# A change to a kernel

A Trainium2 kernel in raw Bass. Each change is traced through the code before it is run; then its result is given, and at the end why.

## The inputs

From the reference program:

~~~python
D_MODEL = 1024
BATCH = 1
SEQ = 256
DEPTH = 2
N_MIXERS = 2
N_POOL_LAYERS = (DEPTH + 1) // 2
N_ATTN_LAYERS = DEPTH // 2
POOL_WINDOWS = (2, 4, 8, 16)
N_POOL_GROUPS = len(POOL_WINDOWS)
POOL_GROUP_DIM = D_MODEL // N_POOL_GROUPS
HEAD_DIM = 64
N_Q_HEADS = D_MODEL // HEAD_DIM
N_KV_HEADS = 4
GQA_GROUP = N_Q_HEADS // N_KV_HEADS
WINDOW = 128
BLOCK = 128
ROPE_THETA = 500000.0
ROT_DIM = HEAD_DIM // 4
D_FF = 2816
LN_EPS = 1e-5
DEEPNORM_ALPHA = (2 * DEPTH) ** 0.25
DEEPNORM_BETA = (8 * DEPTH) ** -0.25
NEG_INF = -1e30
kernel_name = "hybrid_pool_swa_sink_macaron_deepnorm"
_drawn_inputs = setup_inputs
def setup_inputs(seed: int = 0) -> dict:
    key = jax.random.key(seed)
    ks = jax.random.split(key, 16)
    f32 = jnp.float32
    D, F = D_MODEL, D_FF
    QKV = (N_Q_HEADS + 2 * N_KV_HEADS) * HEAD_DIM
    x = jax.random.normal(ks[0], (BATCH, SEQ, D), f32)
    offs = jax.random.randint(ks[1], (BATCH, 1), 0, 1024, dtype=jnp.int32)
    positions = jnp.arange(SEQ, dtype=jnp.int32)[None, :] + offs
    ln_g = 1.0 + 0.02 * jax.random.normal(ks[2], (DEPTH, 3, D), f32)
    ln_b = 0.02 * jax.random.normal(ks[3], (DEPTH, 3, D), f32)
    ffn_w_gate = jax.random.normal(ks[4], (DEPTH, 2, D, F), f32) * D ** -0.5
    ffn_w_up = jax.random.normal(ks[5], (DEPTH, 2, D, F), f32) * D ** -0.5
    ffn_w_down = jax.random.normal(ks[6], (DEPTH, 2, F, D), f32) * (F ** -0.5 * DEEPNORM_BETA)
    pool_w = jax.random.normal(ks[7], (N_POOL_LAYERS, N_POOL_GROUPS, POOL_GROUP_DIM, POOL_GROUP_DIM), f32) * (POOL_GROUP_DIM ** -0.5 * DEEPNORM_BETA)
    pool_b = 0.01 * jax.random.normal(ks[8], (N_POOL_LAYERS, D), f32)
    pool_scale = 1.0 + 0.1 * jax.random.normal(ks[9], (N_POOL_LAYERS, D), f32)
    attn_w_qkv = jax.random.normal(ks[10], (N_ATTN_LAYERS, D, QKV), f32) * D ** -0.5
    attn_b_qkv = 0.01 * jax.random.normal(ks[11], (N_ATTN_LAYERS, QKV), f32)
    attn_sinks = 0.5 * jax.random.normal(ks[12], (N_ATTN_LAYERS, N_Q_HEADS), f32)
    attn_w_o = jax.random.normal(ks[13], (N_ATTN_LAYERS, N_Q_HEADS * HEAD_DIM, D), f32) * ((N_Q_HEADS * HEAD_DIM) ** -0.5 * DEEPNORM_BETA)
    attn_b_o = 0.01 * jax.random.normal(ks[14], (N_ATTN_LAYERS, D), f32)
    return {"x": x, "positions": positions, "ln_g": ln_g, "ln_b": ln_b,
            "ffn_w_gate": ffn_w_gate, "ffn_w_up": ffn_w_up, "ffn_w_down": ffn_w_down,
            "pool_w": pool_w, "pool_b": pool_b, "pool_scale": pool_scale,
            "attn_w_qkv": attn_w_qkv, "attn_b_qkv": attn_b_qkv, "attn_sinks": attn_sinks,
            "attn_w_o": attn_w_o, "attn_b_o": attn_b_o}
def setup_inputs(seed=0):
    import zlib
    import numpy as np
    out = dict(_drawn_inputs(seed))
    spreads = {}
    factors = {'pool_b': 8.0, 'attn_b_qkv': 8.0, 'attn_sinks': 8.0, 'attn_b_o': 8.0}
    for name, (base, spread) in spreads.items():
        noise = np.random.default_rng([zlib.crc32(name.encode()), seed]).standard_normal(out[name].shape)
        drawn = base * np.exp(spread * noise) if base else spread * noise
        out[name] = __import__('jax').numpy.asarray(drawn.astype(out[name].dtype))
    for name, factor in factors.items():
        out[name] = (out[name] * factor).astype(out[name].dtype)
    return out
~~~

## The kernel

This version passes the check below. Parts that the changes do not touch are left out, as marked.

~~~python
import math
from contextlib import ExitStack
import numpy as np
import concourse.bass as bass
from concourse import mybir
P = 128
D = 1024
S = 256
F = 2816
KT = D // P
TT = S // P
UNITS = F // P
# ... lines 13 to 23 left out
SCALE = HD ** -0.5
# ... lines 25 to 27 left out
POOL_UNITS = 2
WO_UNITS = 8
RAW_UNITS = 2
G0 = [0, UNITS, 2 * UNITS, 3 * UNITS + QKV_UNITS]
D0 = [0, UNITS + POOL_UNITS, 2 * UNITS + POOL_UNITS, 3 * UNITS + POOL_UNITS + WO_UNITS]
G_QKV = 3 * UNITS
D_POOL = UNITS
D_WO = 3 * UNITS + POOL_UNITS
# ... lines 36 to 38 left out
D_SLOTS = 4
T_EVENT = {1: 1, 2: 2, 3: 3, 4: 4}
FFN_NORM = [0, 2, 3, 5]
FFN_EVENT = [0, 1, 2, 4]
QKV_EVENT = 3
def trunk_kernel(nc, x, positions, ln_g, ln_b, w_gate, w_up, w_down, pool_w, pool_b, pool_scale,
# ... lines 45 to 51 left out
    with ExitStack() as ctx:
        def sb(name, shape, dt=f32):
            return ctx.enter_context(nc.sbuf_tensor(name, shape, dt))
        def sem(name):
            return ctx.enter_context(nc.semaphore(name))
        raw_g = sb("raw_g", [P, 2, 2, 2048])
        raw_d = sb("raw_d", [P, 2, 2, 1024])
# ... lines 59 to 62 left out
        xT_hi = sb("xT_hi", [P, KT, S], f32r)
        xT_lo = sb("xT_lo", [P, KT, S], f32r)
        hT_hi = sb("hT_hi", [P, D_SLOTS, S], f32r)
        hT_lo = sb("hT_lo", [P, D_SLOTS, S], f32r)
        xn = sb("xn", [P, TT, D])
        ax = sb("ax", [P, TT, D])
        xf = sb("xf", [P, TT, KT, P])
# ... lines 70 to 72 left out
        aux = sb("aux", [P, 2560])
        cst = sb("cst", [P, 4, P])
        lnT = sb("lnT", [P, 2, 6, KT])
        lnrow = ax[0:6 * KT, 1, 0:2 * P].rearrange("p (a c) -> p a c", a=2)
        stats = sb("stats", [P, 2, 6])
        mv = sb("mv", [P, 2, 2])
        rstd = sb("rstd", [P, 2, 2])
        mhalf = sb("mhalf", [P, 1])
        pos_i = sb("pos_i", [P, TT], i32)
        ang = sb("ang", [P, 8, TT, HALF])
        invf = sb("invf", [P, HALF])
        rot = sb("rot", [P, TT, 3, HALF])
        sinkb = sb("sinkb", [P, NQ])
        sm = sb("sm", [P, 2, 6, 4])
# ... lines 87 to 93 stand in the diff
        pT = [gb[:, i, :].rearrange("p (b h q) -> p b h q", b=2, h=4) for i in range(2)]
        ps = ctx.enter_context(nc.psum_tensor("ps", [P, 8, 512], f32))
        ACC = [[ps[:, 2 * t + h, :] for h in range(2)] for t in range(TT)]
        WORK = 4
        g_in = [sem("g_in0"), sem("g_in1")]
        d_in = [sem("d_in0"), sem("d_in1")]
        g_hi_done = sem("g_hi_done")
        g_lo_done = sem("g_lo_done")
        d_hi_done = sem("d_hi_done")
        d_lo_done = sem("d_lo_done")
        d_scaled = sem("d_scaled")
        g_used = sem("g_used")
        d_used = sem("d_used")
# ... lines 107 to 110 left out
        acc_done = sem("acc_done")
        stat_done = sem("stat_done")
        var_done = sem("var_done")
# ... lines 114 to 120 stand in the diff
        u_done = sem("u_done")
        u_hi_done = sem("u_hi_done")
        u_lo_done = sem("u_lo_done")
        axb_done = sem("axb_done")
        bs_done = sem("bs_done")
        x_in = [sem("x_in0"), sem("x_in1")]
# ... lines 127 to 129 left out
        aux_in = sem("aux_in")
# ... lines 131 to 133 left out
        lnT_done = sem("lnT_done")
# ... lines 135 to 158 left out
        def after(eng, s, value):
            if not isinstance(value, int) or value > 0:
                eng.wait_ge(s, value)
        def raw_unit(G, half):
            c = raw_g[:, (G // 2) % 2, half, :].rearrange("p (k f) -> p k f", k=KT)
            return c[:, :, (G % 2) * P:(G % 2 + 1) * P]
        def raw_qkv(G, half):
            return raw_g[:, (G // 2) % 2, G % 2, half * 1024:(half + 1) * 1024].rearrange("p (k f) -> p k f", k=KT)
        def g_half(buf, X, half):
# ... lines 168 to 178 stand in the diff
        @block.sync
        def _(sp):
            gate_v = w_gate.rearrange("l i (k p) f -> (l i) p k f", p=P)
# ... lines 182 to 186 left out
            def load_ffn(f, c, it):
                C, E = G0[f] // 2 + c, D0[f] // 2 + c
                if c == 2:
                    sp.wait_ge(g_used, G0[f] + RAW_UNITS)
# ... lines 191 to 198 left out
                for m in range(2):
                    sp.dma_start(raw_d[:, E % 2, m, :], down_v[f, :, bass.ds(2 * c + m + 4 * it, 1), :].rearrange("p a d -> p (a d)")).then_inc(d_in[E % 2], 16)
            def load_d(E, srcs):
                after(sp, d_lo_done, 2 * (E - 1))
                for m, src in enumerate(srcs):
                    dst = raw_d[:, E % 2, m, :]
                    sp.dma_start(dst.rearrange("p (g d) -> p g d", g=4) if len(src.shape) == 3 else dst, src).then_inc(d_in[E % 2], 16)
            sp.dma_start(cst[:, :, :], masks.rearrange("m p q -> p m q")).then_inc(cst_in, 16)
            for t in range(TT):
                sp.dma_start(xn[:, t, :], x[0, t * P:(t + 1) * P, :]).then_inc(x_in[t], 16)
            for f in range(FFNS):
# ... lines 210 to 216 left out
                if f == 2:
                    for i, j in enumerate((2, 0, 1)):
                        C = G_QKV // 2 + i
# ... lines 220 to 227 left out
            for t in range(TT):
                for h in range(2):
                    sp.wait_ge(y_done, 2 * t + h + 1)
                    sp.dma_start(out[0, t * P:(t + 1) * P, 512 * h:512 * (h + 1)], xn[:, t, 512 * h:512 * (h + 1)]).then_inc(out_done, 16)
            sp.wait_ge(out_done, 64)
        @block.gpsimd
        def _(gp):
            gp.dma_start(band[:, :, :], bands.rearrange("g p c -> p g c")).then_inc(band_in, 16)
            for j in range(HALF):
                gp.memset(invf[:, j:j + 1], float(np.float32(THETA) ** np.float32(-2.0 * j / ROT)))
            gp.memset(mhalf[:, :], -0.5).then_inc(consts, 1)
            gp.memset(kT[:, :, :, :], 0.0).then_inc(kz_done, 1)
            gp.dma_start(aux[:, 0:D], pool_scale[0:1, :].to_broadcast([P, D])).then_inc(aux_in, 16)
            gp.dma_start(aux[:, D:2 * D], pool_b[0:1, :].to_broadcast([P, D])).then_inc(aux_in, 16)
            gp.wait_ge(aux_in, 32)
            gp.tensor_tensor(aux[:, D:2 * D], aux[:, D:2 * D], aux[:, 0:D], ALU.mult).then_inc(bs_done, 1)
            for n in range(6):
                if n > 0:
                    gp.wait_ge(ax_done, 2 * n + 2)
                if n == 4:
# ... lines 248 to 266 stand in the diff
                if n == 3:
                    gp.wait_ge(aux_in, 64)
                    for t in range(TT):
                        gp.wait_ge(ax_done, 2 * (n + 1) + t + 1)
                        gp.tensor_tensor(ax[:, t, :], ax[:, t, :], aux[:, 1536:2560], ALU.add).then_inc(axb_done, 1)
        def attention_act(act, g_split, d_split):
            def wo_split(k):
                d_split(D_WO + k)
            def transposed(chunk):
                for t in range(TT):
                    act.wait_ge(qkT_ps, 2 * chunk + t + 1)
                    bank = ps[:, WORK + 2 + t, :].rearrange("p (a s) -> p a s", a=4)
                    if chunk == 0:
# ... lines 280 to 282 left out
                        act.activation(kT[HD:P, :, 1, t * P:(t + 1) * P], bank[HD:P], ACT.Copy).then_inc(qkT_done, 1)
                    else:
                        act.activation(qT[:, 4 * chunk - 4:4 * chunk, t * P:(t + 1) * P], bank, ACT.Copy).then_inc(qkT_done, 1)
            def diag(i):
                g, n = TASKS[i]
                if n == 1:
                    act.wait_ge(s_done, i + 1)
                    after(act, pT_ps, i - 1)
                    act.activation(sc[i % 2][:, :, :], two_banks[:, :, P:2 * P], ACT.Copy).then_inc(diag_done, 1)
            def exps(i):
                act.wait_ge(m_done, i + 1)
                for h in range(4):
                    act.activation(sc[i % 2][:, h, :], sc[i % 2][:, h, :], ACT.Exp, bias=sm[:, i % 2, 1, h:h + 1],
                                   scale=SCALE, accum_out=sm[:, i % 2, 3, h:h + 1])
                act.activation(sm[:, i % 2, 4, :], sm[:, i % 2, 2, :], ACT.Exp).then_inc(e_done, 1)
            def pT_copy(i):
                if TASKS[i][1] == 0:
                    act.wait_ge(pT_ps, i + 1)
                    act.activation(pT[i % 2][:, 1], ps[:, WORK + 2, :].rearrange("p (h q) -> p h q", h=4), ACT.Copy).then_inc(pT_a, 1)
            def o_hi(i):
                g, n = TASKS[i]
                act.wait_ge(oT_ps, i + 1)
                bank = ps[:, WORK + 3, :].rearrange("p (a e q) -> p a e q", a=2, e=2)
                act.activation(xT_hi[0:HD, 2 * g:2 * g + 2, n * P:(n + 1) * P], bank[0:HD, :, 0, :], ACT.Copy)
                act.activation(xT_hi[HD:P, 2 * g:2 * g + 2, n * P:(n + 1) * P], bank[HD:P, :, 1, :], ACT.Copy).then_inc(oT_hi_done, 1)
            act.wait_ge(qkv_sb, 1)
            act.activation(kd[:, :, :, 1, :], kd[:, :, :, 0, :], ACT.Copy)
            act.activation(vd[:, :, :, 1, :], vd[:, :, :, 0, :], ACT.Copy).then_inc(dup_done, 1)
# ... lines 311 to 321 left out
            for i in range(len(TASKS)):
# ... lines 323 to 326 left out
                pT_copy(i)
                if i + 1 < len(TASKS):
                    exps(i + 1)
# ... lines 330 to 337 stand in the diff
                X, G, src = split_unit(f, u)
                act.wait_ge(g_in[(G // 2) % 2], 32 * (G // 4 + 1) + 32 * it)
                after(act, g_used, (G0[f] + u - 3 if f is not None and u < 4 else G - 1) + 4 * it)
                for half in range(2):
                    act.activation(g_half(g_hi, X, half), src(G, half), ACT.Copy).then_inc(g_hi_done, 1)
            def d_split(E, it=0):
                act.wait_ge(d_in[(E // 2) % 2], 32 * (E // 4 + 1) + 32 * it)
                after(act, d_used, E - D_SLOTS + 1 + 4 * it)
                act.activation(d_hi[:, E % D_SLOTS, :], raw_d[:, (E // 2) % 2, E % 2, :], ACT.Copy).then_inc(d_hi_done, 1)
            def silu_of(f, u, it=0):
                act.wait_ge(g_used, G0[f] + u + 1 + 4 * it)
                act.activation(silu[:, u % 2, :], ps[:, WORK + u % 2, 0:S], ACT.Silu).then_inc(silu_done, 1)
            def h_hi_of(f, u, it=0):
                act.wait_ge(hf_done, UNITS * f + u + 1 + 4 * it)
# ... lines 352 to 383 stand in the diff
                    for u in range(4, 8):
                        unit(f, u, it)
# ... lines 386 to 404 stand in the diff
            turn, parts = 2.0 * math.pi, []
            for i in range(4):
                grid = 2.0 ** (9 + 11 * i)
                part = math.floor(turn * grid) / grid if i < 3 else float(np.float32(turn))
                parts.append(part)
# ... lines 410 to 412 left out
            link(dve.tensor_copy(ang[:, 7, :, 0], pos_i[:, :]))
# ... lines 414 to 431 left out
        def attention_dve(dve, link, note, g_split, d_split):
# ... lines 433 to 459 left out
            def scores(i):
                g, n = TASKS[i]
                s = sc[i % 2]
                if n == 0:
                    dve.wait_ge(s_done, i + 1)
                    after(dve, pT_ps, i - 1)
                    ins = dve.tensor_tensor(s[:, :, :], ps[:, WORK, :].rearrange("p (h j) -> p h j", h=4),
                                            cst[:, 1:2, :].to_broadcast([P, 4, P]), ALU.add)
                else:
                    dve.wait_ge(diag_done, g + 1)
                    ins = dve.copy_predicated(s[:, :, :], cst[:, 2:3, :].bitcast(i32).to_broadcast([P, 4, P]), two_banks[:, :, 0:P])
# ... lines 471 to 477 left out
                dve.tensor_scalar(st[:, 1, :], st[:, 5, :], -1.0, None, ALU.mult).then_inc(m_done, 1)
            def probabilities(i):
# ... lines 480 to 483 left out
                dve.tensor_tensor(sc[i % 2][:, :, :], sc[i % 2][:, :, :], st[:, 0, :].rearrange("p (h a) -> p h a", a=1).to_broadcast([P, 4, P]), ALU.mult).then_inc(p_done, 1)
            def pT_masked(i):
                if TASKS[i][1] == 1:
# ... lines 487 to 489 left out
                    dve.tensor_tensor(pT[i % 2][:, 0], src, prevT[:, :, :].to_broadcast([P, 4, P]), ALU.mult).then_inc(pT_v, 1)
            def o_lo(i):
                g, n = TASKS[i]
                dve.wait_ge(oT_hi_done, i + 1)
                bank = ps[:, WORK + 3, :].rearrange("p (a e q) -> p a e q", a=2, e=2)
# ... lines 495 to 498 left out
            dve.wait_ge(aux_in, 64)
# ... lines 500 to 509 left out
            d_split(D_WO + 3)
            scores(0)
            for i in range(len(TASKS)):
# ... lines 513 to 515 left out
                pT_masked(i)
                if i == 0:
                    chunk(2)
# ... lines 519 to 526 stand in the diff
            def note(ins):
                count[0] += 1
                ins.then_inc(order, 1)
                return count[0]
            def link(ins):
                dve.wait_ge(order, note(ins))
            def g_split(f, u, it=0):
                X, G, src = split_unit(f, u)
                for half in range(2):
                    dve.wait_ge(g_hi_done, 2 * X + half + 1 + 8 * it)
                    dve.tensor_tensor(g_half(g_lo, X, half), src(G, half), g_half(g_hi, X, half).bitcast(f32), ALU.subtract).then_inc(g_lo_done, 1)
            def d_split(E, it=0):
                dve.wait_ge(d_hi_done, E + 1 + 4 * it)
                dve.tensor_tensor(d_lo[:, E % D_SLOTS, :], raw_d[:, (E // 2) % 2, E % 2, :], d_hi[:, E % D_SLOTS, :].bitcast(f32), ALU.subtract).then_inc(d_lo_done, 1)
            def h_of(f, u, it=0):
                dve.wait_ge(silu_done, UNITS * f + u + 1 + 4 * it)
                dve.tensor_tensor(hf[:, u % 2, :], silu[:, u % 2, :], ps[:, WORK + u % 2, S:2 * S], ALU.mult).then_inc(hf_done, 1)
            def h_lo_of(f, u, it=0):
                dve.wait_ge(h_hi_done, UNITS * f + u + 1 + 4 * it)
                slot = (D0[f] + u) % D_SLOTS
# ... lines 547 to 584 stand in the diff
                    at = slice(4 * q, 4 * q + 4), slice(t * P, (t + 1) * P)
                    dve.tensor_tensor(xT_lo[:, at[0], at[1]], xf[:, t, at[0], :], xT_hi[:, at[0], at[1]].bitcast(f32),
                                      ALU.subtract).then_inc(x_lo_done, 1)
# ... lines 588 to 596 stand in the diff
            dve.tensor_copy(lnT[:, :, :, :].rearrange("p a n k -> p (a n k)"), ps[:, 7, 0:96]).then_inc(lnT_done, 1)
            for t in range(TT):
                channel_major(0, t)
# ... lines 600 to 612 stand in the diff
                    for u in range(4, 8):
# ... lines 614 to 692 stand in the diff
                        k, E = 2 * g + j, D_POOL + j
                        if t == 0:
                            pe.wait_ge(u_lo_done, g + 1)
                            if g == 0:
                                pe.wait_ge(d_lo_done, E + 1)
                        tok = slice(t * P, (t + 1) * P)
# ... lines 699 to 705 stand in the diff
            def qkv(c, half, t, used=False):
                X = X_QKV + 2 * c + half
                bank = ps[:, (2 * c + t) % 4, :]
# ... lines 709 to 715 left out
                for j in range(4):
                    w_hi, w_lo = (b[:, X % G_SLOTS, 512 * j:512 * (j + 1)] for b in (g_hi, g_lo))
                    k = 4 * half + j
                    x_hi, x_lo = xT_hi[:, k, tok], xT_lo[:, k, tok]
                    ins = pe.matmul(bank, x_hi, w_hi, start=k == 0, stop=False)
                    if j == 0 and used:
                        ins.then_inc(g_used, 1)
                    pe.matmul(bank, x_hi, w_lo, start=False, stop=False)
                    last = pe.matmul(bank, x_lo, w_hi, start=False, stop=k == KT - 1)
                return last
# ... lines 726 to 732 stand in the diff
                if c == 2:
                    pe.wait_ge(oT_lo_done, 1)
                for t in range(TT):
                    for j in range(4):
                        src = kd[:, t, j, :, :].rearrange("p e d -> p (e d)") if c == 0 else xn[:, t, 512 * (c - 1) + P * j:512 * (c - 1) + P * (j + 1)]
                        last = pe.transpose(ps[:, WORK + 2 + t, P * j:P * (j + 1)], src, ident)
                    last.then_inc(qkT_ps, 1)
            def scores(i):
                g, n = TASKS[i]
                if i == 0:
                    pe.wait_ge(qkT_done, 4)
                    pe.wait_ge(hf_done, 3 * UNITS)
# ... lines 745 to 760 left out
            def values(i):
                g, n = TASKS[i]
                pe.wait_ge(pT_a if n == 0 else pT_v, g + 1)
                after(pe, oT_lo_done, i)
                o = ps[:, WORK + 3, :]
                own = pT[i % 2][:, 1].rearrange("p h q -> p (h q)")
                prev = pT[i % 2][:, 0].rearrange("p h q -> p (h q)")
                v = [vd[:, t, g, :, :].rearrange("p e d -> p (e d)") for t in range(TT)]
# ... lines 769 to 786 stand in the diff
            qkv(0, 1, 0).then_inc(qkv_done, 1)
            qkv(0, 0, 1).then_inc(g_used, 1)
            qkv(0, 1, 1).then_inc(qkv_done, 1)
# ... lines 790 to 801 left out
            for i in range(len(TASKS)):
# ... lines 803 to 808 left out
                probs_T(i)
                if i >= 2:
# ... lines 811 to 819 stand in the diff
            def three(out_, l_hi, l_lo, r_hi, r_lo, start, stop):
                pe.matmul(out_, l_hi, r_hi, start=start, stop=False)
                pe.matmul(out_, l_hi, r_lo, start=False, stop=False)
                return pe.matmul(out_, l_lo, r_hi, start=False, stop=stop)
            def gate_up_raw(f, u, t):
                e, G = FFN_EVENT[f], G0[f] + u
                if u == 0 and t == 0:
                    pe.wait_ge(g_in[(G // 2) % 2], 32 * (G // 4 + 1))
# ... lines 828 to 834 stand in the diff
                    last.then_inc(g_used, 1)
            def gate_up(f, u, it=0):
                X = X0[f] + u
                pe.wait_ge(g_lo_done, 2 * X + 2 + 8 * it)
                pe.wait_ge(hf_done, UNITS * f + u - 1 + 4 * it)
                for m in range(2):
                    for k in range(KT):
                        if u == RAW_UNITS and m == 0 and k == 0:
                            pe.wait_ge(x_lo_done, 4 * FFN_EVENT[f] + 4)
                        w_hi, w_lo = g_half(g_hi, X, m)[:, k, :], g_half(g_lo, X, m)[:, k, :]
                        last = three(ps[:, WORK + u % 2, m * S:(m + 1) * S], w_hi, w_lo,
                                     xT_hi[:, k, :], xT_lo[:, k, :], k == 0, k == KT - 1)
                last.then_inc(g_used, 1)
            def down(E, l_hi, l_lo, ts, first, final, it=0):
                if ts[0] == 0:
                    pe.wait_ge(d_lo_done, E + 1 + 4 * it)
                for t in ts:
                    for h in range(2):
# ... lines 853 to 874 stand in the diff
                            last.then_inc(d_used, used)
                    last.then_inc(tr_done, 1)
            pe.wait_ge(cst_in, 16)
            pe.wait_ge(small_in, 64)
            for a in range(2):
                last = pe.transpose(ps[:, 7, 48 * a:48 * (a + 1)], lnrow[:, a, :], ident[0:48, 0:48])
            last.then_inc(lnT_ps, 1)
            pe.wait_ge(lnT_done, 1)
            for f in range(FFNS):
# ... lines 884 to 891 left out
                with pe.Fori(0, (UNITS - 6) // 4) as it:
                    for u in range(2, 6):
                        gate_up(f, u, it)
                        ffn_down(f, u - 1, it=it)
                last_u = UNITS - 4
                gate_up(f, last_u)
                ffn_down(f, last_u - 1)
                gate_up(f, last_u + 1)
                ffn_down(f, last_u, (0,))
                gate_up(f, last_u + 2)
                ffn_down(f, last_u + 1, (0,))
# ... lines 903 to 912 stand in the diff
                    attention_pe(pe, three, down, transposes)
_INS = ["x", "positions", "ln_g", "ln_b", "ffn_w_gate", "ffn_w_up", "ffn_w_down", "pool_w", "pool_b", "pool_scale",
        "attn_w_qkv", "attn_b_qkv", "attn_sinks", "attn_w_o", "attn_b_o"]
def pool_bands():
    full = np.zeros((4, S, S), np.float64)
    for g, win in enumerate(WINDOWS):
        for s in range(S):
            lo = max(s + 1 - win, 0)
# ... lines 921 to 927 stand in the diff
    return np.stack([eye, (j > q) * NEG, j > q, j >= q]).astype(np.float32)
def kernel(**inputs):
# ... lines 930 to 934 left out
    for name, a in named:
        a = np.ascontiguousarray(a)
        arrays[f"in_{name}"] = a
        args.append(nc.dram_tensor(f"in_{name}", a.shape, mybir.dt.from_np(a.dtype), kind="ExternalInput").ap())
    args.append(nc.dram_tensor("out_y", (1, S, D), mybir.dt.float32, kind="ExternalOutput").ap())
# ... lines 940 to 942 left out
~~~

## The check

Each version is built for the chip and then run in the instruction-level simulator with its race detector on. The run must end, and the outputs must be finite and agree with the reference within bounds. A version can fail by a data race, a semaphore race, a deadlock, NaN or inf, wrong values, a read of memory that it has not written, or a refusal by the build. The simulator fills memory that was never written with NaN and refuses most reads of bytes that still belong to an earlier tile. The race detector takes semaphore waits and drains, with what follows from them, as order. Queue order serves between TensorE's matmuls and transposes, except in the row-tile case below; on another engine it does not order a compute instruction's write after an earlier compute instruction's read, whatever the distance. It also counts as data races, when nothing orders them, two engines on one PSUM bank and 32-partition quadrant, reads included; two matmuls from different row tiles of one tiling mode into one bank and quadrant; and two Pool instructions in which different Q7 cores both read or both write the same 16 partitions, the cores being counted from each operand's start partition. A wait on an engine's compute instruction covers its earlier compute instructions. Most reads of SBUF or PSUM bytes last written under another tensor's name are refused, padding included.

## Change 1, to the kernel above

~~~diff
--- before.py
+++ after.py
@@ -87,7 +87,7 @@
         vd = sb("vd", [P, TT, NKV, 2, HD])
         qT = sb("qT", [P, KT, S])
         kT = sb("kT", [P, NKV, 2, S])
-        band = qT[:, :, :].rearrange("p k s -> p (k s)")[:, 0:4 * 272].rearrange("p (g c) -> p g c", g=4)
+        band = qT[:, :, :].rearrange("p k s -> p (k s)")[:, 0:4 * 384].rearrange("p (g c) -> p g c", g=4)
         kd = xf[:, 0].rearrange("p k s -> p (k s)").rearrange("p (t g e d) -> p t g e d", t=TT, g=NKV, e=2)
         sc = [silu[:, :, :].rearrange("p a s -> p (a s)").rearrange("p (h j) -> p h j", h=4),
               hf[:, :, :].rearrange("p a s -> p (a s)").rearrange("p (h j) -> p h j", h=4)]
@@ -114,7 +114,8 @@
         rstd_done = sem("rstd_done")
         xn_done = sem("xn_done")
         tr_done = sem("tr_done")
-        xf_done = sem("xf_done")
+        xf_lo_done = sem("xf_lo_done")
+        xf_up_done = sem("xf_up_done")
         x_hi_done = sem("x_hi_done")
         x_lo_done = sem("x_lo_done")
         ax_done = sem("ax_done")
@@ -168,11 +169,8 @@
             return buf[:, X % G_SLOTS, half * 1024:(half + 1) * 1024].rearrange("p (k f) -> p k f", k=KT)
         def split_unit(f, u):
             return (X_QKV + u, G_QKV + u, raw_qkv) if f is None else (X0[f] + u, G0[f] + u, raw_unit)
-        def ahead(f, u):
-            if u + 2 < UNITS:
-                return f, u + 2
-            return None if f == 3 else (None, u + 2 - UNITS) if f == 2 else (f + 1, u + 2 - UNITS + RAW_UNITS)
         two_banks = ps[:, WORK:WORK + 2, :].rearrange("p b (h j) -> p (b h) j", h=2)
+        axb = xf[:, :, :, :].rearrange("p t k s -> p t (k s)")
         rtmp = xf[:, 1, 0:2, :].rearrange("p a (h j) -> p a h j", h=8)
         prevT = xf[:, 1, 2:3, :]
         block = ctx.enter_context(nc.Block())
@@ -248,19 +246,23 @@
                     gp.wait_ge(oT_ps, len(TASKS))
                 gp.dma_start(gb[:, 0, :], ln_g[n // 3, n % 3:n % 3 + 1, :].to_broadcast([P, D])).then_inc(gb_in, 16)
                 gp.dma_start(gb[:, 1, :], ln_b[n // 3, n % 3:n % 3 + 1, :].to_broadcast([P, D])).then_inc(gb_in, 16)
+                if n == 0:
+                    for k in range(POOL_UNITS):
+                        raw = raw_d[:, (D_POOL // 2) % 2, k, :]
+                        if k == 0:
+                            gp.wait_ge(d_in[(D_POOL // 2) % 2], 32 * (D_POOL // 4 + 1))
+                        gp.tensor_tensor(raw, raw, aux[:, 0:D], ALU.mult).then_inc(d_scaled, 1)
+                    gp.wait_ge(bs_done, 1)
                 for t in range(TT):
                     gp.wait_ge(stat_done, 2 * n + t + 1)
                     gp.tensor_scalar(rstd[:, t, 0:1], mv[:, t, 1:2], EPS, None, ALU.add).then_inc(var_done, 1)
                     gp.wait_ge(var_done, 2 * n + t + 1)
                     gp.tensor_tensor(rstd[:, t, 1:2], rstd[:, t, 0:1], mhalf[:, :], ALU.pow).then_inc(rstd_done, 1)
                 if n == 0:
-                    gp.wait_ge(bs_done, 1)
-                    gp.wait_ge(u_done, KT // 2)
                     for t in range(TT):
                         gp.wait_ge(ax_done, 2 * (n + 1) + t + 1)
-                        gp.tensor_tensor(ax[:, t, :], ax[:, t, :], aux[:, D:2 * D], ALU.add).then_inc(axb_done, 1)
+                        gp.tensor_tensor(axb[:, t, :], ax[:, t, :], aux[:, D:2 * D], ALU.add).then_inc(axb_done, 1)
                 if n == 1:
-                    gp.wait_ge(d_scaled, 2)
                     gp.wait_ge(axb_done, 2)
                     gp.dma_start(aux[:, 0:1536], b_qkv[0:1, :].to_broadcast([P, 1536])).then_inc(aux_in, 16)
                     gp.dma_start(aux[:, 1536:2560], b_o[0:1, :].to_broadcast([P, D])).then_inc(aux_in, 16)
@@ -330,8 +332,6 @@
                 o_hi(i)
                 if i >= 4:
                     wo_split(i)
-            for u in range(RAW_UNITS, RAW_UNITS + 2):
-                g_split(3, u)
         @block.scalar
         def _(act):
             def g_split(f, u, it=0):
@@ -352,32 +352,45 @@
                 act.activation(hT_hi[:, (D0[f] + u) % D_SLOTS, :], hf[:, u % 2, :], ACT.Copy).then_inc(h_hi_done, 1)
             def unit(f, u, it=0):
                 silu_of(f, u, it)
-                late = u + 2 >= UNITS
-                if late:
-                    h_hi_of(f, u, it)
-                if u >= RAW_UNITS and ahead(f, u):
-                    g_split(*ahead(f, u), it)
-                if not late:
-                    h_hi_of(f, u, it)
-                    d_split(D0[f] + u + 2, it)
-            def x_hi(e):
+                if 1 <= u < UNITS - 2:
+                    g_split(f, u + 2, it)
+                h_hi_of(f, u, it)
+                if u + 1 < UNITS:
+                    d_split(D0[f] + u + 1, it)
+            def channel_major(e):
                 for t in range(TT):
-                    for q in range(2):
-                        act.wait_ge(xf_done, 4 * e + 2 * t + q + 1)
-                        act.activation(xT_hi[:, 4 * q:4 * q + 4, t * P:(t + 1) * P], xf[:, t, 4 * q:4 * q + 4, :], ACT.Copy).then_inc(x_hi_done, 1)
+                    act.wait_ge(tr_done, 4 * e + 2 * t + 2)
+                    bank = ps[:, WORK + 3, :].rearrange("p (k s) -> p k s", k=4)
+                    if e == 0:
+                        last = act.activation(xf[:, t, 4:8, :], bank, ACT.Copy)
+                    else:
+                        for k in range(4, 8):
+                            last = act.activation(xf[:, t, k, :], bank[:, k - 4, :], ACT.Identity, bias=lnT[:, 1, e, k:k + 1],
+                                                  scale=lnT[:, 0, e, k:k + 1])
+                    last.then_inc(xf_up_done, 1)
+                    if e == QKV_EVENT:
+                        x_hi(e, t)
+                if e == QKV_EVENT:
+                    g_split(None, 1)
+                else:
+                    for t in range(TT):
+                        x_hi(e, t)
+            def x_hi(e, t):
+                for q, ready in enumerate((xf_lo_done, xf_up_done)):
+                    act.wait_ge(ready, 2 * e + t + 1)
+                    act.activation(xT_hi[:, 4 * q:4 * q + 4, t * P:(t + 1) * P], xf[:, t, 4 * q:4 * q + 4, :], ACT.Copy).then_inc(x_hi_done, 1)
             act.dma_start(lnrow[:, 0, :], ln_g.rearrange("l n (k p) -> (l n k) p", p=P)).then_inc(small_in, 16)
             act.dma_start(lnrow[:, 1, :], ln_b.rearrange("l n (k p) -> (l n k) p", p=P)).then_inc(small_in, 16)
             act.dma_start(pos_i[:, :], positions[0].rearrange("(t p) -> p t", p=P), allow_slow_non_contiguous=True).then_inc(small_in, 16)
             act.dma_start(sinkb[:, :], sinks[0:1, :].to_broadcast([P, NQ])).then_inc(small_in, 16)
-            x_hi(0)
+            act.wait_ge(lnT_done, 1)
+            channel_major(0)
             act.wait_ge(ang_done, 1)
             act.activation(rot[:, :, 1, :], ang[:, 0], ACT.Sin)
             act.activation(rot[:, :, 0, :], ang[:, 1], ACT.Sin).then_inc(sin_done, 1)
-            for u in range(RAW_UNITS, RAW_UNITS + 2):
-                g_split(0, u)
+            g_split(0, RAW_UNITS)
             for f in range(FFNS):
-                for u in range(2):
-                    d_split(D0[f] + u)
+                d_split(D0[f])
                 for u in range(4):
                     unit(f, u)
                 with act.Fori(0, (UNITS - 6) // 4) as it:
@@ -386,19 +399,23 @@
                 for u in range(UNITS - 2, UNITS):
                     unit(f, u)
                 if f == 0:
+                    for k in range(POOL_UNITS):
+                        act.wait_ge(d_scaled, k + 1)
+                        d_split(D_POOL + k)
                     for c in range(KT // 2):
                         act.wait_ge(u_done, c + 1)
                         act.activation(xT_hi[:, 2 * c:2 * c + 2, :], ps[:, WORK + c, :].rearrange("p (a s) -> p a s", a=2), ACT.Copy).then_inc(u_hi_done, 1)
-                    for k in range(POOL_UNITS):
-                        act.wait_ge(d_scaled, k + 1)
-                        d_split(D_POOL + k)
-                    x_hi(1)
+                    channel_major(1)
+                    g_split(1, RAW_UNITS)
                 if f == 1:
-                    x_hi(2)
+                    channel_major(2)
+                    g_split(2, RAW_UNITS)
                 if f == 2:
-                    x_hi(QKV_EVENT)
+                    g_split(None, 0)
+                    channel_major(QKV_EVENT)
                     attention_act(act, g_split, d_split)
-                    x_hi(4)
+                    channel_major(4)
+                    g_split(3, RAW_UNITS)
         def rotary_tables(dve, link):
             dve.wait_ge(small_in, 64)
             dve.wait_ge(consts, 1)
@@ -519,8 +536,6 @@
                 o_lo(i)
                 if i >= 4:
                     d_split(D_WO + i)
-            for u in range(RAW_UNITS, RAW_UNITS + 2):
-                g_split(3, u)
         @block.vector
         def _(dve):
             count = [0]
@@ -547,38 +562,40 @@
                 dve.tensor_tensor(hT_lo[:, slot, :], hf[:, u % 2, :], hT_hi[:, slot, :].bitcast(f32), ALU.subtract).then_inc(h_lo_done, 1)
             def unit(f, u, it=0):
                 h_of(f, u, it)
-                late = u + 2 >= UNITS
-                if late:
-                    h_lo_of(f, u, it)
-                if u >= RAW_UNITS and ahead(f, u):
-                    g_split(*ahead(f, u), it)
-                if not late:
-                    h_lo_of(f, u, it)
-                    d_split(D0[f] + u + 2, it)
-            def normalise(n, t, coef):
-                dve.wait_ge(acc_done, 2 * n + t + 1)
-                at = [note(dve.scalar_tensor_tensor(xn[:, t, 512 * h:512 * (h + 1)], ACC[t][h], coef,
-                                                    ax[:, t, 512 * h:512 * (h + 1)], ALU.mult, ALU.add)) for h in range(2)]
+                if 1 <= u < UNITS - 2:
+                    g_split(f, u + 2, it)
+                h_lo_of(f, u, it)
+                if u + 1 < UNITS:
+                    d_split(D0[f] + u + 1, it)
+                if f > 0 and u in (2, 3):
+                    residual(FFN_EVENT[f], u - 2)
+            def normalise(n, t, coef, filler=None, res=ax):
+                halves = [slice(512 * h, 512 * (h + 1)) for h in range(2)]
+                at = []
                 for h in range(2):
+                    dve.wait_ge(acc_done, 4 * n + 2 * t + h + 1)
+                    at.append(note(dve.scalar_tensor_tensor(xn[:, t, halves[h]], ACC[t][h], coef, res[:, t, halves[h]], ALU.mult, ALU.add)))
                     dve.wait_ge(order, at[h])
-                    last = dve.bn_stats(stats[:, h, :], xn[:, t, 512 * h:512 * (h + 1)])
+                    last = dve.bn_stats(stats[:, h, :], xn[:, t, halves[h]])
                     if h == 0:
                         note(last)
                 link(last)
                 dve.bn_aggr(mv[:, t, :], stats[:, :, :].rearrange("p a b -> p (a b)")).then_inc(stat_done, 1)
+                if filler:
+                    filler(t)
                 dve.wait_ge(rstd_done, 2 * n + t + 1)
-                dve.tensor_scalar(xn[:, t, :], xn[:, t, :], mv[:, t, 0:1], rstd[:, t, 1:2], ALU.subtract, ALU.mult).then_inc(xn_done, 1)
+                for h in range(2):
+                    dve.tensor_scalar(xn[:, t, halves[h]], xn[:, t, halves[h]], mv[:, t, 0:1], rstd[:, t, 1:2],
+                                      ALU.subtract, ALU.mult).then_inc(xn_done, 1)
             def channel_major(e, t):
-                for q in range(2):
-                    dve.wait_ge(tr_done, 4 * e + 2 * t + q + 1)
-                    bank = ps[:, WORK + 2 + q, :].rearrange("p (k s) -> p k s", k=4)
-                    if e == 0:
-                        last = dve.tensor_copy(xf[:, t, 4 * q:4 * q + 4, :], bank)
-                    else:
-                        for k in range(4):
-                            last = dve.tensor_scalar(xf[:, t, 4 * q + k, :], bank[:, k, :], lnT[:, 0, e, 4 * q + k:4 * q + k + 1],
-                                                     lnT[:, 1, e, 4 * q + k:4 * q + k + 1], ALU.mult, ALU.add)
-                    last.then_inc(xf_done, 1)
+                dve.wait_ge(tr_done, 4 * e + 2 * t + 1)
+                bank = ps[:, WORK + 2, :].rearrange("p (k s) -> p k s", k=4)
+                if e == 0:
+                    last = dve.tensor_copy(xf[:, t, 0:4, :], bank)
+                else:
+                    for k in range(4):
+                        last = dve.tensor_scalar(xf[:, t, k, :], bank[:, k, :], lnT[:, 0, e, k:k + 1], lnT[:, 1, e, k:k + 1], ALU.mult, ALU.add)
+                last.then_inc(xf_lo_done, 1)
             def x_lo(e, t):
                 for q in range(2):
                     dve.wait_ge(x_hi_done, 4 * e + 2 * t + q + 1)
@@ -588,9 +605,7 @@
             def residual(n, t):
                 if t == 0:
                     dve.wait_ge(gb_in, 32 * (n + 1))
-                    dve.wait_ge(xn_done, 2 * n + 1)
-                if t == 1:
-                    dve.wait_ge(xn_done, 2 * n + 2)
+                dve.wait_ge(xn_done, 4 * n + 2 * t + 2)
                 link(dve.scalar_tensor_tensor(ax[:, t, :], xn[:, t, :], ALPHA, gb[:, 0, :], ALU.mult, ALU.mult))
                 dve.scalar_tensor_tensor(ax[:, t, :], gb[:, 1, :], ALPHA, ax[:, t, :], ALU.mult, ALU.add).then_inc(ax_done, 1)
             dve.wait_ge(lnT_ps, 1)
@@ -600,13 +615,11 @@
             for t in range(TT):
                 x_lo(0, t)
             rotary_tables(dve, link)
-            for u in range(RAW_UNITS, RAW_UNITS + 2):
-                g_split(0, u)
+            g_split(0, RAW_UNITS)
             for t in range(TT):
                 dve.tensor_scalar(ax[:, t, :], xn[:, t, :], ALPHA, None, ALU.mult).then_inc(ax_done, 1)
             for f in range(FFNS):
-                for u in range(2):
-                    d_split(D0[f] + u)
+                d_split(D0[f])
                 for u in range(4):
                     unit(f, u)
                 with dve.Fori(0, (UNITS - 6) // 4) as it:
@@ -614,79 +627,72 @@
                         unit(f, u, it)
                 for u in range(UNITS - 2, UNITS):
                     unit(f, u)
-                n = FFN_NORM[f]
                 if f == 0:
                     for t in range(TT):
-                        normalise(0, t, 0.5)
+                        normalise(0, t, 0.5, filler=lambda t: d_split(D_POOL + t))
                         residual(0, t)
-                    dve.wait_ge(aux_in, 32)
-                    for k in range(POOL_UNITS):
-                        E = D_POOL + k
-                        if k == 0:
-                            dve.wait_ge(d_in[(E // 2) % 2], 32 * (E // 4 + 1))
-                        dve.tensor_tensor(raw_d[:, (E // 2) % 2, E % 2, :], raw_d[:, (E // 2) % 2, E % 2, :], aux[:, 0:D], ALU.mult).then_inc(d_scaled, 1)
                     for c in range(KT // 2):
                         dve.wait_ge(u_hi_done, c + 1)
                         dve.tensor_tensor(xT_lo[:, 2 * c:2 * c + 2, :], ps[:, WORK + c, :].rearrange("p (a s) -> p a s", a=2),
                                           xT_hi[:, 2 * c:2 * c + 2, :].bitcast(f32), ALU.subtract).then_inc(u_lo_done, 1)
-                    for k in range(POOL_UNITS):
-                        d_split(D_POOL + k)
-                    dve.wait_ge(axb_done, 2)
-                    for t in range(TT):
-                        normalise(1, t, 1.0)
+                    for t in range(TT):
+                        dve.wait_ge(axb_done, t + 1)
+                        normalise(1, t, 1.0, res=axb)
                         channel_major(1, t)
                     for t in range(TT):
                         x_lo(1, t)
-                    for t in range(TT):
-                        residual(1, t)
-                elif f < 3:
-                    for t in range(TT):
-                        normalise(n, t, 0.5)
-                        channel_major(f + 1, t)
-                        if f == 2:
-                            x_lo(f + 1, t)
-                    if f != 2:
-                        for t in range(TT):
-                            x_lo(f + 1, t)
-                    for t in range(TT):
-                        residual(n, t)
-                    if f == 2:
-                        attention_dve(dve, link, note, g_split, d_split)
-                        dve.wait_ge(axb_done, 4)
-                        for t in range(TT):
-                            normalise(4, t, 1.0)
-                            channel_major(4, t)
-                        for t in range(TT):
-                            x_lo(4, t)
-                        for t in range(TT):
-                            residual(4, t)
+                    g_split(1, RAW_UNITS)
+                elif f == 1:
+                    for t in range(TT):
+                        normalise(2, t, 0.5)
+                        channel_major(2, t)
+                    for t in range(TT):
+                        x_lo(2, t)
+                    g_split(2, RAW_UNITS)
+                elif f == 2:
+                    for t in range(TT):
+                        normalise(3, t, 0.5, filler=lambda t: g_split(None, 0) if t == 0 else None)
+                        channel_major(QKV_EVENT, t)
+                        x_lo(QKV_EVENT, t)
+                    g_split(None, 1)
+                    for t in range(TT):
+                        residual(3, t)
+                    attention_dve(dve, link, note, g_split, d_split)
+                    for t in range(TT):
+                        dve.wait_ge(axb_done, TT + t + 1)
+                        normalise(4, t, 1.0)
+                        channel_major(4, t)
+                    for t in range(TT):
+                        x_lo(4, t)
+                    g_split(3, RAW_UNITS)
                 else:
                     for t in range(TT):
                         normalise(5, t, 0.5)
                         if t == 0:
                             dve.wait_ge(gb_in, 32 * 6)
-                        dve.wait_ge(xn_done, 10 + t + 1)
                         for h in range(2):
+                            dve.wait_ge(xn_done, 4 * 5 + 2 * t + h + 1)
                             y = xn[:, t, 512 * h:512 * (h + 1)]
                             link(dve.tensor_tensor(y, y, gb[:, 0, 512 * h:512 * (h + 1)], ALU.mult))
                             dve.tensor_tensor(y, y, gb[:, 1, 512 * h:512 * (h + 1)], ALU.add).then_inc(y_done, 1)
         def pool_pe(pe, three):
             pe.wait_ge(band_in, 16)
             pe.wait_ge(hf_done, UNITS)
-            for c in range(KT // 2):
-                for k in (2 * c, 2 * c + 1):
-                    b = band[:, k // 2, :]
-                    o = ps[:, WORK + c, (k % 2) * S:(k % 2 + 1) * S]
-                    if k == 0:
-                        pe.wait_ge(ax_done, 3)
-                    ins = pe.matmul(o[:, 0:P], ax[:, 0, k * P:(k + 1) * P], b[:, 0:P], start=True, stop=True)
-                    if k == 0:
-                        ins.then_inc(d_used, 1)
-                    if k == 0:
-                        pe.wait_ge(ax_done, 4)
-                    pe.matmul(o[:, P:2 * P], ax[:, 1, k * P:(k + 1) * P], b[:, P:2 * P], start=True, stop=False)
-                    last = pe.matmul(o[:, P:P + 16], ax[:, 0, k * P:(k + 1) * P], b[:, 2 * P:2 * P + 16], start=False, stop=True)
-                last.then_inc(u_done, 1)
+            for t in range(TT):
+                for c in range(KT // 2):
+                    for k in (2 * c, 2 * c + 1):
+                        b = band[:, k // 2, :]
+                        o = ps[:, WORK + c, (k % 2) * S:(k % 2 + 1) * S]
+                        if k == 0:
+                            pe.wait_ge(ax_done, 3 + t)
+                        if t == 0:
+                            last = pe.matmul(o, ax[:, 0, k * P:(k + 1) * P], b[:, 0:S], start=k % 2 == 0, stop=False)
+                            if k == 0:
+                                last.then_inc(d_used, 1)
+                        else:
+                            last = pe.matmul(o[:, P:S], ax[:, 1, k * P:(k + 1) * P], b[:, S:S + P], start=False, stop=k % 2 == 1)
+                    if t == 1:
+                        last.then_inc(u_done, 1)
             for t in range(TT):
                 for g in range(len(WINDOWS)):
                     for j in range(2):
@@ -699,7 +705,8 @@
                         w_hi, w_lo = (b[:, E % D_SLOTS, g * GC:(g + 1) * GC] for b in (d_hi, d_lo))
                         last = three(ACC[t][g // 2][:, (g % 2) * GC:(g % 2 + 1) * GC], xT_hi[:, k, tok], xT_lo[:, k, tok],
                                      w_hi, w_lo, j == 0, j == 1)
-                last.then_inc(acc_done, 1)
+                    if g % 2 == 1:
+                        last.then_inc(acc_done, 1)
         def attention_pe(pe, three, down, transposes):
             ident = cst[:, 0, :]
             e = QKV_EVENT
@@ -726,7 +733,8 @@
             def to_channels(c):
                 if c == 0:
                     pe.wait_ge(dup_done, 1)
-                    pe.wait_ge(xf_done, 4 * e + 4)
+                    pe.wait_ge(xf_lo_done, 2 * e + 2)
+                    pe.wait_ge(xf_up_done, 2 * e + 2)
                 else:
                     pe.wait_ge(qkv_sb, c + 1)
                     pe.wait_ge(qkT_done, 2 * c)
@@ -769,18 +777,14 @@
                 if n == 1:
                     pe.matmul(o, v[0], prev, start=True, stop=False)
                 pe.matmul(o, v[n], own, start=n == 0, stop=True).then_inc(oT_ps, 1)
-            def wo(k, ts=(0, 1), norm=False):
+            def wo(k, ts=(0, 1)):
                 if ts[0] == 0:
                     pe.wait_ge(oT_lo_done, 2 * (k // 2) + (2 if ts[-1] == 1 else 1))
                     if k == 0:
                         pe.wait_ge(qkv_sb, 3)
                 else:
                     pe.wait_ge(oT_lo_done, 2 * (k // 2) + 2)
-                last = down(D_WO + k, xT_hi[:, k, :], xT_lo[:, k, :], ts, k == 0, k == WO_UNITS - 1)
-                if norm:
-                    last.then_inc(acc_done, 1)
-                elif ts[-1] == 1:
-                    last.then_inc(d_used, 1)
+                down(D_WO + k, xT_hi[:, k, :], xT_lo[:, k, :], ts, k == 0, k == WO_UNITS - 1)
             transposes(e, 0, used=1)
             qkv(0, 0, 0)
             transposes(e, 1)
@@ -811,9 +815,9 @@
                     wo(i - 2)
                 values(i)
             wo(6, (0,))
-            wo(7, (0,), norm=True)
+            wo(7, (0,))
             wo(6, (1,))
-            wo(7, (1,), norm=True)
+            wo(7, (1,))
         @block.tensor
         def _(pe):
             ident = cst[:, 0, :]
@@ -828,7 +832,7 @@
                 for m in range(2):
                     for k in range(KT):
                         if m == 0 and k % 4 == 0:
-                            pe.wait_ge(xf_done, 4 * e + 2 * t + k // 4 + 1)
+                            pe.wait_ge((xf_lo_done, xf_up_done)[k // 4], 2 * e + t + 1)
                         last = pe.matmul(ps[:, WORK + u % 2, m * S + t * P:m * S + (t + 1) * P], raw_unit(G, m)[:, k, :],
                                          xf[:, t, k, :], start=k == 0, stop=k == KT - 1)
                 if t == TT - 1:
@@ -853,22 +857,20 @@
                         w_hi, w_lo = (b[:, E % D_SLOTS, 512 * h:512 * (h + 1)] for b in (d_hi, d_lo))
                         tok = slice(t * P, (t + 1) * P)
                         last = three(ACC[t][h], l_hi[:, tok], l_lo[:, tok], w_hi, w_lo, first, final)
-                return last
-            def ffn_down(f, u, ts=(0, 1), it=0, norm=None):
+                        if final:
+                            last.then_inc(acc_done, 1)
+                if not final and ts[-1] == TT - 1:
+                    last.then_inc(d_used, 1)
+            def ffn_down(f, u, ts=(0, 1), it=0):
                 if ts[0] == 0:
                     pe.wait_ge(h_lo_done, UNITS * f + u + 1 + 4 * it)
                 E = D0[f] + u
-                final = u == UNITS - 1 and norm is not None
-                last = down(E, hT_hi[:, E % D_SLOTS, :], hT_lo[:, E % D_SLOTS, :], ts, u == 0, final, it)
-                if final:
-                    last.then_inc(acc_done, 1)
-                elif ts[-1] == TT - 1:
-                    last.then_inc(d_used, 1)
+                final = u == UNITS - 1
+                down(E, hT_hi[:, E % D_SLOTS, :], hT_lo[:, E % D_SLOTS, :], ts, u == 0, final, it)
             def transposes(e, t, used=0):
                 for q in range(2):
-                    if q == 0:
-                        pe.wait_ge(*((xn_done, 2 * e + t + 1) if e > 0 else (x_in[t], 16)))
-                    after(pe, xf_done, 4 * e + 2 * t + q - 1)
+                    pe.wait_ge(*((xn_done, 4 * e + 2 * t + q + 1) if e > 0 else (x_in[t], 16)))
+                    after(pe, (xf_lo_done, xf_up_done)[q], 2 * e + t)
                     for k in range(4 * q, 4 * q + 4):
                         last = pe.transpose(ps[:, WORK + 2 + q, (k % 4) * P:(k % 4 + 1) * P], xn[:, t, k * P:(k + 1) * P], ident)
                         if k == 0 and used:
@@ -903,10 +905,10 @@
                 gate_up(f, last_u + 3)
                 ffn_down(f, last_u + 2, (0,))
                 ffn_down(f, last_u, (1,))
-                ffn_down(f, last_u + 3, (0,), norm=FFN_NORM[f])
+                ffn_down(f, last_u + 3, (0,))
                 ffn_down(f, last_u + 1, (1,))
                 ffn_down(f, last_u + 2, (1,))
-                ffn_down(f, last_u + 3, (1,), norm=FFN_NORM[f])
+                ffn_down(f, last_u + 3, (1,))
                 if f == 0:
                     pool_pe(pe, three)
                 if f == 2:
@@ -921,7 +923,7 @@
             full[g, lo:s + 1, s] = 1.0 / (s + 1 - lo)
             full[g, s, s] -= 1.0
     full /= ALPHA
-    return np.concatenate([full[:, :P, :P], full[:, P:, P:], full[:, :P, P:P + 16]], axis=2).astype(np.float32)
+    return np.concatenate([full[:, :P, :], full[:, P:, P:]], axis=2).astype(np.float32)
 def attention_masks():
     q, j = np.arange(P)[:, None], np.arange(P)[None, :]
     eye = (q == j)
~~~

### Trace

1. Hunks in order.
- `band` view in `qT` grows from 4*272 to 4*384 columns.
- `xf_done` becomes `xf_lo_done` and `xf_up_done`.
- `ahead` is removed; `axb` views `xf`.
- Pool scales `raw_d`, and writes `axb` at n=0 instead of `ax`; the `d_scaled` and `u_done` waits go.
- Act and DVE `unit`: `g_split` u+2 from u=1, `d_split` u+1 rather than u+2. Stage-end `g_split`s are explicit.
- Act takes xf blocks 4..7 from bank 7, DVE blocks 0..3 from bank 6.
- `normalise` works by half: `acc_done` and `xn_done` count four per norm. `residual` moves into units 2 and 3 for f>0.
- `pool_pe` runs t outermost with wide band matmuls.
- PE `down` increments `acc_done` per half; the transposes wait per half.
- `pool_bands` is [4,128,384].

2. Band shape. `full[:, :P, :]` gives 256 columns and `full[:, P:, P:]` 128, so 384. 4*384 = 1536 fits in qT's 2048. The kernel reads `b[:, 0:S]` and `b[:, S:S + P]`, which match.

3. Pool PSUM bits. Bank 4+c holds k=2c in columns 0..255 and k=2c+1 in 256..511. Does `start=k % 2 == 0` break the odd half? The even matmul clears the bank's bits and writes its half. The odd one has start=False on clear bits, so it overwrites; at t=1 columns 128..255 of each half have set bits and accumulate. The Trainium skill's PSUM page describes exactly this idiom (first_mm only on the first matmul in the bank, disjoint columns). Columns 0..127 never see a stop, but that flag has no observable effect on hardware by the same page. The values equal the former ones, as the longest window is 16.

4. Pool readers. Banks 4 and 5 were read by silu and h; `pe.wait_ge(hf_done, UNITS)` closes that. `ax[:,0]` and `ax[:,1]` are ready at `ax_done` 3 and 4. `u_done` comes only at t=1, so no Act read meets a PE write in its bank. ACC banks are rewritten after `u_lo_done`, later on DVE than both `normalise(0)` calls.

5. `axb` in `xf`. Who still reads xf when Pool writes at `ax_done` 3? PE `gate_up_raw` of f=0 precedes the `acc_done` that DVE waited on. Act `x_hi(0)` precedes `x_hi_done`, which DVE `x_lo` waited on. DVE's own reads are earlier than that increment. DVE reads `axb` after `axb_done` t+1, then `dve.wait_ge(order, at[h])`. The rewrites of xf follow `tr_done`, from PE, from `xn_done`, from later DVE instructions. Ordered, and under one tensor name.

6. Pool's scaling. D_POOL=22: `d_in[1]` at 32*6=192, the sixth odd load, which `load_d(11)` starts after `d_lo_done` 20. That is split in unit 18, independent of Pool. `aux_in` 32 was waited on before. Act waits on `d_scaled` k+1, DVE on `d_hi_done`. The later DMA into `aux` lost `d_scaled` 2, but `gp.wait_ge(axb_done, 2)` is on later Pool instructions and covers the scaling reads.

7. Pool-weight split slots. E=22 waits `d_used` 19, E=23 waits 20. The tail downs of units 18, 19, 20 bring 19, 20, 21, all before the last `acc_done`; the pool's first matmul brings 22. The filler inside `normalise(0,t)` therefore cannot hold up something it needs.

8. `g_split` coverage. `g_split(f,2)` comes first; u=1 splits 3, u=2 splits 4, u=3 splits 5, loop trips 4..19 split 6..21, units 20 and 21 none. The order of X is unchanged. Waits: u=2 in f=1 gives G0-1=21, u=3 gives 22; u=4 gives G0+3, which `silu_of(f,2)` already required. PE `gate_up(3)` needs the split made in unit 1, after `h_of(1)`; no cycle.

9. `d_split` coverage. D0 first, then unit u splits u+1, up to 21 in unit 20. Does `hT_hi` still have a free slot at `h_hi_of(u)`? `d_split(D0+u)` ran in unit u-1 and waited for `d_used` E-3, so E-4 is finished: exactly enough. With f=1, u=0, E=24: `d_used` 21 covers E=20. For DVE, `d_hi_done` carries it over. In the loop E shifts by 4 per trip, so slot and parity stay and waits add 4 or 32.

10. hf reuse on DVE: `h_of(u)` overwrites what `h_lo_of(u-2)` read. PE runs `ffn_down(u-2)` with its `h_lo_done` wait before `gate_up(u)`; `silu_done` u+1 then covers it. The tail keeps this with the `(0,)` downs. Raw chunks: for c > 2, load c needs units 2c-4 and 2c-3 split and is needed by unit 2c-2's split; both have already been split by then. The exact SP waits are left out.

11. `acc_done`: final `down` gives two per t, `wo(7)` likewise, pool at g=1 and g=3. Six norms of four match 4n+2t+h+1. `d_used` is skipped when final and supplied as before. PE works in the second half's bank while DVE reads the first half's: separate banks.

12. `normalise` on DVE. The `order` wait at each half stands before its `bn_stats`, `link(last)` before `bn_aggr`. The next write of `stats` follows `rstd_done`, which depends on `stat_done`, so `bn_aggr` is over. `tensor_scalar` rewrites xn after the linked reads.

13. Moved residuals. `ax_done` totals: 2 initially, 4, 6, 8, 10, 12. f=1 unit 2 waits `gb_in` 64; Pool n=1 issues that after `ax_done` 4. f=2 needs 96, issued after 6. f=3 needs 160, issued after 10 and `oT_ps`. Does xn survive until then? Only the next `normalise`, or the attention block after `residual(3)`, writes it. The write of `ax` for n=1 follows `acc_done` from PE after its band reads, and `axb_done` 2 after Pool's reads.

14. Act `channel_major`. `lnT_done` is waited for first. Identity with bias `lnT[:,1]` and scale `lnT[:,0]` is the same affine as on DVE; pointer bias and scale are allowed, and Act may read PSUM. PE reuses bank 6 or 7 after `xf_lo_done` or `xf_up_done` 2e+t. `gate_up_raw` waits 2e+t+1 by `k // 4`, and xT writes follow all old PE readers through `tr_done`.

15. Event 3. Act: `g_split(None,0)`, t=0 transfer and `x_hi`, t=1, `g_split(None,1)`. DVE: filler split 0, transfer, `x_lo(3,0)`, then t=1, then split 1. PE: transposes 0, `qkv(0,0,0)`, transposes 1, `qkv(0,1,0)`. The first qkv needs split 0 and x of t=0, both available; transposes 1 do not need split 1. No cycle. `to_channels` waits for both halves at 2e+2=8. Some qkv waits are left out.

16. Event 4: `axb_done` 3 then 4 per t; Pool adds in place in `ax`. kd and prevT in xf are dead by then. `g_split(3,2)` waits `g_used` 71, and unit 1's split waits 72; 71 is given by the qkv matmuls and 72 by the first matmul of `scores(1)`.

17. Output: each half waits 20+2t+h+1, the `xn_done` of that half, and `y_done` still counts four.

18. Weighing: no fault was found. The riskiest new access is Pool's write of `axb` over `xf`, closed by `gp.wait_ge(ax_done, 2 * (n + 1) + t + 1)` together with `dve.wait_ge(axb_done, t + 1)`. What remains open is SP's left-out waits and the odd-half start flags. A pass is expected.

Verdict before the run: it passes the check (chance of passing: 84 in 100).

### Result

The version passed the check.

## Why change 1 passed

A near version failed with a data race:

~~~text
RaceCondition: Single-core race (core 0)
READ(raw_g) without proper synchronization with prior op WRITE(raw_g) that updates g_in0 to 208, but this READ only waited on g_in0 >= 192. The prior op is SDMA packets on HWDGE queue of SP (qSPDynamicHW) engines 0,1,2,3,4,5,6,7,8,9,10,11,12,13,14,15 (#53 on engine 0).
Prior Instruction I-142 :  SP DMACopy wait:S[g_lo_done]>=40 out=[dt.float32@raw_g_set:[[8192, 128], [256, 8], [1, 256]]] in=[dt.float32@in_ffn_w_gate_set+2883840:[[2816, 128], [360448, 8], [1, 256]]] queue=qSPDynamicHW mode=Copy oob_is_err=True cce_op=AluOpType.bypass single_packet=False ant_dge_precooked=True  update:S[g_in0]+=16
[cut]
~~~

From that version to this one:

~~~diff
--- before.py
+++ after.py
@@ -392,10 +392,11 @@
             for f in range(FFNS):
                 d_split(D0[f])
-                for u in range(5):
+                for u in range(4):
                     unit(f, u)
                 with act.Fori(0, (UNITS - 6) // 4) as it:
-                    for u in range(5, 9):
+                    for u in range(4, 8):
                         unit(f, u, it)
-                unit(f, UNITS - 1)
+                for u in range(UNITS - 2, UNITS):
+                    unit(f, u)
                 if f == 0:
                     for k in range(POOL_UNITS):
@@ -620,10 +621,11 @@
             for f in range(FFNS):
                 d_split(D0[f])
-                for u in range(5):
+                for u in range(4):
                     unit(f, u)
                 with dve.Fori(0, (UNITS - 6) // 4) as it:
-                    for u in range(5, 9):
+                    for u in range(4, 8):
                         unit(f, u, it)
-                unit(f, UNITS - 1)
+                for u in range(UNITS - 2, UNITS):
+                    unit(f, u)
                 if f == 0:
                     for t in range(TT):
~~~

The fragile place is how the static guard `if 1 <= u < UNITS - 2:` meets the loop offset. The code supplies the rule: the guard sees the Python `u`, never `u + 4 * it`. With `for u in range(4, 8):` and four trips, the loop runs units 4 to 19 and splits 6 to 21. Units 20 and 21 run outside it, under `for u in range(UNITS - 2, UNITS):`, where the guard stops them.

The near version looped over `range(5, 9)`. Its last trip ran unit 20 as `u` = 8, so the guard passed and unit 22 was split, which does not exist in that FFN. `g_hi_done` and `g_lo_done` then stood 2 too high, at 42 instead of 40.

DVE's `g_split` has no `g_in` wait of its own, only `dve.wait_ge(g_hi_done, ...)`. For `g_split(1, RAW_UNITS)` it asks for 41 and 42, which the surplus split already gave. Act's proper wait, `g_in0` >= 224 for G = 24, no longer stood behind it.

The message fits: the write that takes `g_in0` to 208 is the gate half of FFN 1's columns from 256, and the read had only 192 behind it, the chunk of G 20 and 21. The reader is likely that DVE subtraction; the message is cut before naming it.

The trace in hindsight. The forecast was right. Step 8 decided it: "loop trips 4..19 split 6..21, units 20 and 21 none" is the count that the near version broke. It did not add that DVE's split relies on `g_hi_done` alone to know the DMA has landed. Step 18 put the greatest risk on Pool's `axb` write instead, which step 5 closed.

Steps 10 and 15 rested partly on left-out SP and qkv waits, and step 16's 71 and 72 on left-out `g_used` increments and an unprinted `QKV_UNITS`. The pass settles these for the checker, along with the start flags of the odd halves of the pool banks; a chip run of them is not run.

To carry over. When work is prefetched from a software-offset loop under a static guard, add the trip offset to the last trip and check that the guard still excludes the final units. One surplus increment on a running counter can let the next phase's consumer pass before its DMA has landed, if the consumer relies on that counter alone to know that it has.
